# A change to a kernel

A Trainium2 kernel in Tile. Each change is traced through the code before it is run; then its result is given, and at the end why.

## The inputs

From the reference program:

~~~python
D_MODEL = 1024
BATCH = 1
SEQ = 2048
DEPTH = 1
HEAD_DIM = 64
FOX_HEADS = 8
SB_HEADS = 4
POOL_GROUPS = 4
POOL_WINDOWS = (2, 4, 8, 16)
POOL_GROUP_DIM = 64
FOX_W = FOX_HEADS * HEAD_DIM
SB_W = SB_HEADS * HEAD_DIM
POOL_W = POOL_GROUPS * POOL_GROUP_DIM
D_MIX = FOX_W + POOL_W + SB_W
Q_BLOCK = 128
EPS = 1e-6
NEG = -1e30
IN_SPLITS = (
    FOX_W, FOX_W, FOX_W, FOX_W,
    FOX_HEADS,
    POOL_W, POOL_W,
    SB_W, SB_W, SB_W, SB_W,
)
D_IN = sum(IN_SPLITS)
kernel_name = "hybrid_fox_pool_stickbreak_parallel_heads"
_drawn_inputs = setup_inputs
def setup_inputs(seed: int = 0) -> dict:
    key = jax.random.key(seed)
    ks = jax.random.split(key, 10)
    x = jax.random.normal(ks[0], (BATCH, SEQ, D_MODEL), jnp.float32)
    norm_g = 1.0 + 0.02 * jax.random.normal(ks[1], (DEPTH, D_MODEL), jnp.float32)
    w_in = jax.random.normal(ks[2], (DEPTH, D_MODEL, D_IN), jnp.float32) * D_MODEL ** -0.5
    b_f = jax.random.uniform(ks[3], (DEPTH, FOX_HEADS), jnp.float32, 1.0, 4.0)
    q_norm_g = 1.0 + 0.02 * jax.random.normal(ks[4], (DEPTH, HEAD_DIM), jnp.float32)
    k_norm_g = 1.0 + 0.02 * jax.random.normal(ks[5], (DEPTH, HEAD_DIM), jnp.float32)
    w_pool = jax.random.normal(ks[6], (DEPTH, POOL_GROUPS, POOL_GROUP_DIM, POOL_GROUP_DIM), jnp.float32) * POOL_GROUP_DIM ** -0.5
    pool_scale = 1.0 + 0.02 * jax.random.normal(ks[7], (DEPTH, POOL_W), jnp.float32)
    w_out = jax.random.normal(ks[8], (DEPTH, D_MIX, D_MODEL), jnp.float32) * D_MIX ** -0.5
    return {"x": x, "norm_g": norm_g, "w_in": w_in, "b_f": b_f, "q_norm_g": q_norm_g,
            "k_norm_g": k_norm_g, "w_pool": w_pool, "pool_scale": pool_scale, "w_out": w_out}
def setup_inputs(seed=0):
    import zlib
    import numpy as np
    out = dict(_drawn_inputs(seed))
    spreads = {}
    factors = {'norm_g': 5.034, 'q_norm_g': 8.0, 'k_norm_g': 8.0, 'pool_scale': 8.0}
    for name, (base, spread) in spreads.items():
        noise = np.random.default_rng([zlib.crc32(name.encode()), seed]).standard_normal(out[name].shape)
        drawn = base * np.exp(spread * noise) if base else spread * noise
        out[name] = __import__('jax').numpy.asarray(drawn.astype(out[name].dtype))
    for name, factor in factors.items():
        out[name] = (out[name] * factor).astype(out[name].dtype)
    return out
~~~

## The kernel

This version passes the check below. Parts that the changes do not touch are left out, as marked.

~~~python
import math
from contextlib import ExitStack, nullcontext
import concourse.bass as bass
import concourse.tile as tile
from concourse import mybir
from concourse._compat import with_exitstack
from concourse.masks import make_identity
F32 = mybir.dt.float32
F16 = mybir.dt.float16
BF16 = mybir.dt.bfloat16
AF = mybir.ActivationFunctionType
ALU = mybir.AluOpType
AX = mybir.AxisListType
PSUM = bass.MemoryType.PSUM
DRAM = bass.MemoryType.DRAM
P = 128
KT = 8
D = 1024
HD = 64
NH = 4
EPS = 1e-06
HS = 1024.0
WS = 32768.0
QS = 4096.0
PS = 16384.0
BS = 1024.0
NEG = -2.0 ** 120
LB = 5
SPD = 6
KPD = 2
MXD = 0
GTD = 0
BAL = 1
GR4 = 0
GR2 = 1
QSB = 2
SWE = 'vv'
KCE = 'v'
SCD = 5
M5 = 2
FE = 's'
OMS = 'g'
WLO = 'v'
XLO = 'v'
HSQ = 0
HAT = 0
HPV = 0
MAN = 0
HSC = 0
HFI = 0
HNM = 0
HGT = 0
HLG = 0
HLW = 0
HSP = 0
PJ = 4
SPB = 'sp'
RW = 13
CUN = 8
LEAD = 10
DEPTH = 3
TB = 4
PB = 5
FHIA = 'sv'
FHIB = 'ssv'
FLO = 'gg'
SHI = 'v'
SLO = 'gg'
SA = 'vvvg'
LX = 3
PAT = [5, 7, 9, 10, 11, 12, 12, 12, 13, 14, 14, 14, 15, 15, 15, 15]
XTRA = 29
LEAD0 = 19
LEADS = {0: 21, 1: 10, 2: 10, 3: 11, 4: 10, 5: 10, 6: 10, 7: 6, 8: 6, 9: 9, 10: 16, 11: 12, 12: 16, 13: 17, 14: 23, 15: 19, 16: 16, 17: 14, 18: 10, 19: 21, 20: 18, 21: 10, 22: 7, 23: 8, 24: 9, 25: 8, 26: 21, 27: 15, 28: 14, 29: 23, 30: 18, 31: 27, 32: 24, 33: 23, 34: 12, 35: 12, 36: 9, 37: 10, 38: 5, 39: 0, 40: 0, 41: 3, 42: 13, 43: 8, 44: 4, 45: 6, 46: 9}
VB = 5
GB = 1
XD = 9
HQ = 'yyyyyyyy'
HF = 3
OG = 'g'
OGN = 0
LAH = (1, 1, 1, 3, 2)
XB = 2
HPX = (0, 0, 0, 0, 0)
QB4 = 'y'
QW = 'y'
QPARK = 's'
QLX = 's'
QGAT = 'y'
QCD = 'g'
QSPR = 'y'
QMIX = 'y'
QOL = 'y'
QOR = 'y'
QOUT = 'y'
PN = 8
MN = 0
ML = 0
OA = 0
IA = (15,)
IB = (0, 15)
IS = (0, 15)
IO = (0,)
# ... lines 104 to 110 left out
PBK = 4
CU0 = 2
LTA = (16, 16, 20)
LTB = (16, 16, 20)
LTS = (10, 10, 10)
KB = 5
QB = 1
QNB = 1
QTB = 3
WINDOWS = (2, 4, 8, 16)
@with_exitstack
def hybrid(ctx: ExitStack, tc, xN, w_in, w_pT, w_out, ng, b_f, qg, kg, w_pool, p_scale, bands, out):
    nc = tc.nc
    v, s, g, t, sy = nc.vector, nc.scalar, nc.gpsimd, nc.tensor, nc.sync
    S = xN.shape[0]
    NT = S // P
    CH = min(1024, S)
    const = ctx.enter_context(tc.tile_pool(name="const", bufs=1))
    wpl = ctx.enter_context(tc.tile_pool(name="wpl", bufs=KT))
    big = ctx.enter_context(tc.tile_pool(name="big", bufs=1))
    xp = ctx.enter_context(tc.tile_pool(name="xp", bufs=2))
    at = ctx.enter_context(tc.tile_pool(name="at", bufs=2))
    sm = ctx.enter_context(tc.tile_pool(name="sm", bufs=3))
    pj = ctx.enter_context(tc.tile_pool(name="pj", bufs=PJ, space=PSUM))
    ps = ctx.enter_context(tc.tile_pool(name="ps", bufs=2, space=PSUM))
    po = ctx.enter_context(tc.tile_pool(name="po", bufs=8 - 4 - PJ, space=PSUM)) if PJ < 4 else pj
    ot = "o" if PJ < 4 else "pj"
    def first(n):
        return tc.high_priority(offset=n) if n else nullcontext()
    def pick(pattern, k):
        return {"v": v, "g": g, "s": s}[pattern[k % len(pattern)]]
    def dq(k):
        return {"y": sy, "s": s, "g": g}[k]
    waiting = []
    def later(k, fn):
        if k:
            waiting.append([k, fn])
        else:
            fn()
    def tick(k=1):
        for w_ in waiting:
            w_[0] -= k
        due = [w_ for w_ in waiting if w_[0] <= 0]
        waiting[:] = [w_ for w_ in waiting if w_[0] > 0]
        for _, fn in due:
            fn()
    dr = ctx.enter_context(tc.tile_pool(name="dr", bufs=1, space=DRAM))
    mix = [dr.tile([P, D], F32, name=f"mix{j}", tag=f"mix{j}") for j in range(NT)]
    gat = [dr.tile([P, D], F32, name=f"gat{j}", tag=f"gat{j}") for j in range(NT)]
    xTd = [dr.tile([P, 2, KT, P], F16, name=f"xTd{j}", tag=f"xTd{j}") for j in range(NT)]
    cd = [dr.tile([8, P], F32, name=f"cd{j}", tag=f"cd{j}") for j in range(NT)]
    s.preload_act_table_set("natural_log_exp_and_others")
    ident = const.tile([P, P], F32, name="ident")
    make_identity(nc, ident)
    ones = const.tile([P, P], F32, name="ones")
    g.memset(ones, 1.0)
    tri = const.tile([P, P], F32, name="tri")
    g.affine_select(tri, ones, [[-1, P]], ALU.is_ge, 0.0, base=0, channel_multiplier=1)
    id16 = const.tile([P, P], BF16, name="id16")
    g.tensor_copy(id16, ident)
    zero = at.tile([P, P], BF16, name="zero", tag="oa")
    g.memset(zero, 0.0)
    cmask = const.tile([P, P], BF16, name="cmask")
    g.affine_select(cmask, zero, [[1, P]], ALU.is_ge, NEG, base=0, channel_multiplier=-1)
    ngt = const.tile([P, KT], F32, name="ngt")
    bft = const.tile([P, 8], F32, name="bft")
    qgt = const.tile([P, HD], F32, name="qgt")
    kgt = const.tile([P, HD], F32, name="kgt")
    gain = const.tile([P, HD], F32, name="gain")
    gmax = const.tile([P, 1], F32, name="gmax")
    ginv = const.tile([P, 1], F32, name="ginv")
    c1 = const.tile([P, 1], F32, name="c1")
    c1i = const.tile([P, 1], F32, name="c1i")
    def gains():
        v.tensor_tensor(gain, qgt, kgt, ALU.mult)
        v.tensor_reduce(gmax, gain, AX.X, ALU.max, apply_absolute_value=True)
        v.tensor_scalar(gmax, gmax, 1e-20, None, ALU.max, ALU.bypass)
        v.reciprocal(ginv, gmax)
        v.tensor_scalar(gain, gain, ginv[:, 0:1], None, ALU.mult, ALU.bypass)
        v.tensor_scalar(c1, gmax, 1.0 / (8.0 * QS * QS), None, ALU.mult, ALU.bypass)
        v.reciprocal(c1i, c1)
    tiny = const.tile([P, 1], F32, name="tiny")
    g.memset(tiny, 1e-30)
    nsum = const.tile([P, 8], F32, name="nsum")
    g.memset(nsum, 0.0)
    def rsqrt(y, a, n, tag):
        l_ = sm.tile([P, n], F32, name=f"l_{tag}", tag=f"rs{n}")
        s.activation(l_, a, AF.Ln)
        s.activation(y, l_, AF.Exp, scale=-0.5)
        q_ = sm.tile([P, n], F32, name=f"q_{tag}", tag=f"rs{n}")
        v.tensor_tensor(q_, y, y, ALU.mult)
        v.tensor_tensor(q_, q_, a, ALU.mult)
        v.tensor_scalar(q_, q_, -0.5, 1.5, ALU.mult, ALU.add)
        v.tensor_tensor(y, y, q_, ALU.mult)
    class Weights:
        def __init__(self, name, src, c0, widths, gains):
            self.name, self.src, self.c0, self.widths, self.gains = name, src, c0, widths, gains
            self.n = sum(widths)
            self.fa = const.tile([P, KT * len(widths)], F32, name=f"fa{name}")
            self.nf = KT * len(widths)
        def raw(self, kt, a, what):
            c = self.c0 + sum(self.widths[:a])
            wr = xp.tile([P, self.widths[a]], F32, name=f"{what}{self.name}_{kt}_{a}", tag="raw", bufs=LX)
            dq(QW).dma_start(wr, self.src[kt * P:(kt + 1) * P, c:c + self.widths[a]])
            return wr
        def measure(self, kt):
            for a, n in enumerate(self.widths):
                wr = self.raw(kt, a, "wm")
                junk = at.tile([P, n], BF16, name=f"jk{self.name}_{kt}_{a}", tag="pp", bufs=PB)
                acc = self.fa[:, a * KT + kt:a * KT + kt + 1]
                s.activation(junk, wr, AF.Square, scale=ngt[:, kt:kt + 1] if self.gains else 1.0, accum_out=acc)
        def scale(self):
            nm = self.name
            fs = sm.tile([P, 2], F32, name=f"fs{nm}", tag="fs", bufs=1)
            g.memset(fs, 0.0)
            v.tensor_reduce(fs[:, 0:1], self.fa[:, 0:self.nf], AX.X, ALU.add)
            pb = ps.tile([P, 1024], F32, name=f"pb{nm}", tag="sp") if SPB == "sp" else pj.tile([P, 512], F32, name=f"pb{nm}", tag="pj") if SPB == "pj" else po.tile([P, 512], F32, name=f"pb{nm}", tag=ot)
            t.matmul(pb[:, 0:2], ones, fs, start=True, stop=True)
            sw = const.tile([P, 1], F32, name=f"sw{nm}")
            s.activation(sw, pb[:, 0:1], AF.Ln, bias=tiny[:, 0:1])
            s.activation(sw, sw, AF.Exp, scale=-0.5)
            v.tensor_scalar(sw, sw, WS, None, ALU.mult, ALU.bypass)
            iw = const.tile([P, 1], F32, name=f"iw{nm}")
            v.reciprocal(iw, sw)
            ks = const.tile([P, KT], F32, name=f"ks{nm}")
# ... lines 236 to 254 left out
        def slots(self, kt, a):
            if a:
                return const.tile([P, 2, self.widths[a]], F16, name=f"w{self.name}_{kt}_{a}")
            return wpl.tile([P, 2, self.widths[a]], F16, name=f"w{self.name}_{kt}", tag="w")
        def fetch(self, kt):
            n = self.widths[0]
            if kt == 0:
                self.held = big.tile([P, KT, n], F32, name="held", tag="aux")
                self.heldf = sm.tile([P, KT, self.widths[1]], F32, name="heldf", tag="heldf", bufs=1)
                s.dma_start(self.heldf, self.src[:, self.c0 + n:self.c0 + self.n].rearrange("(k p) c -> p k c", p=P))
                self.raw = lambda kt, a, what: self.heldf[:, kt] if a else self.held[:, kt]
            sy.dma_start(self.held[:, kt], self.src[kt * P:(kt + 1) * P, self.c0:self.c0 + n])
        def weigh(self, kt, eng):
            held = self.held[:, kt]
            junk = at.tile([P, self.widths[0]], BF16, name=f"jh_{kt}", tag="L", bufs=LB) if eng is s else at.tile([P, self.widths[0]], BF16, name=f"jh_{kt}", tag="pp", bufs=PB)
            acc = self.fa[:, kt:kt + 1]
            if eng is s:
                s.activation(junk, held, AF.Square, scale=ngt[:, kt:kt + 1], accum_out=acc)
            else:
                v.tensor_tensor_reduce(junk, held, held, self.g2[:, kt:kt + 1], 0.0, ALU.mult, ALU.add, acc)
        def weigh_few(self):
            self.g2 = sm.tile([P, KT], F32, name="g2", tag="g2", bufs=1)
            v.tensor_tensor(self.g2, ngt, ngt, ALU.mult)
            jf = at.tile([P, KT, 8], F32, name="jf", tag="oa")
            v.tensor_tensor(jf, self.heldf, ngt.unsqueeze(2).broadcast_to([P, KT, 8]), ALU.mult)
            v.tensor_tensor(jf, jf, jf, ALU.mult)
            v.tensor_reduce(self.fa[:, KT:KT + 1], jf, AX.XY, ALU.add)
    def project(psum, x, w, a, c0, n):
        for kt in range(KT):
            wt = w.w[kt][a]
            for i, (xa, wa) in enumerate(((0, 0), (0, 1), (1, 0))):
                t.matmul(psum, x[:, xa, kt, :], wt[:, wa, c0:c0 + n], start=(kt == 0 and i == 0), stop=(kt == KT - 1 and i == 2))
            yield
    def project_few(psum, x, w):
        for kt in range(KT):
            wt = w.w[kt][1]
            n = w.widths[1]
            t.matmul(psum[:, 0:2 * n], x[:, 0, kt, :], wt, start=kt == 0, stop=False)
            t.matmul(psum[:, 0:n], x[:, 1, kt, :], wt[:, 0, :], start=False, stop=kt == KT - 1)
            yield
    def together(gens):
        for kt in range(KT):
            for gen in gens:
                next(gen)
                yield
    def pairs16(hi, lo, src, scale, eng=v):
        s.activation(hi, src, AF.Copy, scale=scale)
        eng.scalar_tensor_tensor(lo, src, scale, hi, ALU.mult, ALU.subtract)
    def rows_of(j):
        xn = xp.tile([P, D], F32, name=f"xn{j}", tag="raw", bufs=LX)
        sy.dma_start(xn, xN[j * P:(j + 1) * P, :])
        return xn
    def squares(j, xn):
        junk = at.tile([P, D], BF16, name=f"xj{j}", tag="pp", bufs=PB)
        ssq = sm.tile([P, 1], F32, name=f"ssq{j}", tag="ssq")
        s.activation(junk, xn, AF.Square, accum_out=ssq)
        return ssq
    def unit_of(j, ssq):
        v.tensor_scalar(ssq, ssq, 1.0 / D, EPS, ALU.mult, ALU.add)
        r = sm.tile([P, 1], F32, name=f"r{j}", tag="r")
        rsqrt(r, ssq, 1, f"x{j}")
        v.tensor_scalar(r, r, HS, None, ALU.mult, ALU.bypass)
        return r
    def make_x(j, rows=None):
        if rows is None:
            xn = rows_of(j)
            rows = xn, unit_of(j, squares(j, xn))
        xn, r = rows
        return transpose_rows(xn, r, f"x{j}", j)
    def transpose_rows(src, scale, tag, park=None):
        pp = at.tile([P, 2 * D], F16, name=f"pp{tag}", tag="pp", bufs=PB)
        pairs16(pp[:, 0:D], pp[:, D:2 * D], src, scale[:, 0:1], pick(XLO, park or 0))
        x = xp.tile([P, 2, KT, P], F16, name=f"xT{tag}", tag="xT", bufs=XB)
        sy.dma_start_transpose(x.rearrange("p a k t -> p (a k) t"), pp)
        if park is not None:
            keep_x(park, x)
        return x
    def keep_x(j, x):
        later(KPD, lambda: dq(QPARK).dma_start(xTd[j], x))
    def load_x(j, ph):
        x = xp.tile([P, 2, KT, P], F16, name=f"xT{ph}{j}", tag="xT", bufs=XB)
        dq(QLX).dma_start(x, xTd[j])
        return x
    def chunks(base):
        if S - base <= CH:
            return [(base, S)]
        cut = (base + (512 if base % 512 == 0 else 0)) // 512 * 512 + 512 if not BAL else (S - 512 if base >= S - 1536 else S - CH)
        cut = S - CH if not BAL else cut
        return [(base, cut), (cut, S)]
    def scores(h, qT, Kc, c0, c1_, tag, mask):
        sp = ps.tile([P, 1024], F32, name=f"sp{tag}", tag="sp")
        off = c0 % 512
        b = c0
        while b < c1_:
            e = min(c1_, (b // 512 + 1) * 512)
            m_ = mask and b == c0
            for a in range(2):
                t.matmul(sp[:, b - c0 + off:e - c0 + off], qT[:, a * NH + h, :], Kc[b // 512][:, h, b % 512:b % 512 + e - b], start=(a == 0), stop=(a == 1 and not m_))
            if m_:
                t.matmul(sp[:, off:off + P], id16, cmask, start=False, stop=True)
            b = e
        return sp[:, off:off + c1_ - c0]
    def group(n):
        return 4 if n <= GR4 * P else 2 if n <= GR2 * P else 1
    shared = {}
    def split_t(p32, n, tag, h, all_, hi_eng, lo_eng):
        G = group(all_)
        k = h % G
        if k == 0:
            shared["pp"] = at.tile([P, 2 * CH], F16, name=f"pp{tag}", tag="pp", bufs=PB)
            shared["tt"] = at.tile([P, 2 * CH // P, P], F16, name=f"tt{tag}", tag="tt", bufs=TB)
        if G == 1:
            pp, tt = shared.pop("pp"), shared.pop("tt")
        else:
            pp, tt = shared["pp"], shared["tt"]
        o_ = 2 * n * k
        hi, lo = pp[:, o_:o_ + n], pp[:, o_ + n:o_ + 2 * n]
        if hi_eng is s:
            s.copy(hi, p32)
        else:
            hi_eng.tensor_copy(hi, p32)
        lo_eng.tensor_tensor(lo, p32, hi, ALU.subtract)
        if k == G - 1:
            sy.dma_start_transpose(tt[:, :2 * n * G // P, :], pp[:, :2 * n * G])
        return tt[:, o_ // P:(o_ + 2 * n) // P]
    def pv(o, h, parts, Vc):
        first = True
        for n_, (c0, c1_, tt) in enumerate(parts):
            nb = (c1_ - c0) // P
            for b in range(nb):
                jj = c0 // P + b
                vt = Vc[jj // 4][:, jj % 4, h, :]
                last = n_ == len(parts) - 1 and b == nb - 1
                t.matmul(o[:, 0:P], tt[:, b, :], vt, start=first, stop=False)
                t.matmul(o[:, 0:HD], tt[:, nb + b, :], vt[:, 0:HD], start=False, stop=last)
                first = False
    def heads(ap):
        return ap.rearrange("p (h d) -> p h d", h=NH)
    placed, spread_, mixed = set(), set(), set()
    def stacks(tag, j, qsrc, ksrc, sc, Kc):
        st = at.tile([P, 2, NH, P], F16, name=f"st{tag}", tag="qs", bufs=QSB)
        pairs16(st[:, 0, :, 0:HD], st[:, 0, :, HD:P], heads(ksrc), sc)
        pairs16(st[:, 1, :, 0:HD], st[:, 1, :, HD:P], heads(qsrc), sc)
        qT = at.tile([P, 2 * NH, P], F16, name=f"qT{tag}", tag="qT", bufs=QTB)
        if j % 4 == 3:
            Kc[j // 4] = big.tile([P, NH, 512], F16, name=f"K{tag}", tag="K", bufs=KB)
        o_ = (j % 4) * P
        sy.dma_start_transpose(qT, st.rearrange("p a h d -> p (a h d)"))
        def place():
            pick(KCE, 0).tensor_copy(Kc[j // 4][:, :, o_:o_ + P], qT[:, 0:NH])
            for k in range(2):
                pick(SWE, k).tensor_copy(qT[k * HD:k * HD + HD, 0:NH], qT[HD - k * HD:P - k * HD, NH:2 * NH])
            placed.add(tag)
        later(SCD, place)
        return qT
    def values(ph, i, j, Vc, src):
        if i % 4 == 0:
            Vc[j // 4] = big.tile([P, 4, NH, P], F16, name=f"V{ph}_{i}", tag="V", bufs=VB)
        vt = Vc[j // 4][:, j % 4, :, :]
        pairs16(vt[:, :, 0:HD], vt[:, :, HD:P], heads(src), 1.0 / WS)
    ring = [0]
    def keep_gate(ph, i, j, src, iw, c):
        if ph == "p" or ph == "s" and i > 2:
            gt = phases[3].spare(ring[0] % 7)
            ring[0] += 1
        else:
            gt = at.tile([P, 256], F32, name=f"gt{ph}_{i}", tag="gt", bufs=GB)
        with first(HGT):
            s.activation(gt, src, AF.Copy, scale=iw[:, 0:1])
        later(GTD, lambda: dq(QGAT).dma_start(gat[j][:, c:c + 256], gt))
    class Fox:
        def __init__(self, ph, w, cols):
            self.ph, self.w, self.cols = ph, w, cols
            self.first = ph == "a"
            self.col = 0 if self.first else 256
            self.Vc = {}
            self.ctx = {}
            self.late = []
        def start(self):
            ph = self.ph
            self.Kc = {}
            iw = self.w.iw
            if not self.first:
                self.room()
            self.i2 = const.tile([P, 1], F32, name=f"i2{ph}")
            v.tensor_scalar(self.i2, iw, iw[:, 0:1], 1.0 / HD, ALU.mult, ALU.mult)
            self.iq = const.tile([P, 1], F32, name=f"iq{ph}")
            v.tensor_scalar(self.iq, iw, QS, None, ALU.mult, ALU.bypass)
            self.iv = const.tile([P, 1], F32, name=f"iv{ph}")
            v.tensor_scalar(self.iv, iw, WS, None, ALU.mult, ALU.bypass)
        def room(self):
            self.negc = big.tile([P, NH, S], F32, name=f"negc{self.ph}", tag="aux")
        def x(self, i):
            j = NT - 1 - i
            return make_x(j) if self.first else load_x(j, self.ph)
        def forget(self, i, j, x, cff):
            pf = pj.tile([P, 512], F32, name=f"pf{i}", tag="pj")
            for _ in project_few(pf, x, self.w):
                pass
            return pf, self.logs(i, pf)
        def logs(self, i, pf, scale=None):
            u = sm.tile([P, 8], F32, name=f"u{i}", tag="u")
# ... lines 457 to 461 left out
            e = sm.tile([P, 8], F32, name=f"e{i}", tag="e")
            s.activation(e, u, AF.Abs)
            s.activation(e, e, AF.Exp, scale=-1.0)
            w1 = sm.tile([P, 8], F32, name=f"w1{i}", tag="w1")
            v.tensor_scalar(w1, e, 1.0, None, ALU.add, ALU.bypass)
            lw = sm.tile([P, 8], F32, name=f"lw{i}", tag="lw")
# ... lines 468 to 471 left out
            nl = sm.tile([P, 8], F32, name=f"nl{i}", tag="nl")
# ... lines 473 to 475 left out
        def cumulate(self, i, j, pf, nl):
            t.matmul(pf[:, 64:72], tri, nl, start=True, stop=False)
            t.matmul(pf[:, 64:72], ones, nsum, start=False, stop=True)
            v.tensor_tensor(nsum, nsum, nl, ALU.add)
            cn = sm.tile([P, 8], F32, name=f"cn{i}", tag="cn")
            v.tensor_copy(cn, pf[:, 64:72])
            return pf, cn
        def rows(self, i, j, pf, cn):
            t.transpose(pf[0:8, 128:256], cn, ident)
            cr = sm.tile([8, P], F32, name=f"cr{i}", tag="cr")
            v.tensor_copy(cr, pf[0:8, 128:256])
            dq(QCD).dma_start(cd[j], cr)
        def begin(self, xn):
            self.pf0 = po.tile([P, 512], F32, name="pf0", tag=ot)
            self.both = ps.tile([P, 1024], F32, name="pqkv0", tag="sp")
            xt = ps.tile([P, 1024], F32, name="xt0", tag="sp")
            for kt in range(KT):
                t.transpose(xt[:, kt * P:(kt + 1) * P], xn[:, kt * P:(kt + 1) * P], ident)
            self.xg = at.tile([P, KT, P], F32, name="xg0", tag="tt", bufs=TB)
            v.tensor_tensor(self.xg, xt.rearrange("p (k b) -> p k b", k=KT), ngt.unsqueeze(2).broadcast_to([P, KT, P]), ALU.mult)
        def direct(self, kt):
            w = self.w
            edge = dict(start=kt == 0, stop=kt == KT - 1)
            t.matmul(self.pf0[:, 0:8], self.xg[:, kt], w.heldf[:, kt], **edge)
            for c in (0, 512):
                t.matmul(self.both[:, c:c + 512], self.xg[:, kt], w.held[:, kt, c:c + 512], **edge)
        def opened(self, r):
            j = NT - 1
            rr = sm.tile([P, 1], F32, name="r0", tag="r0", bufs=1)
            v.tensor_scalar(rr, r, 1.0 / HS, None, ALU.mult, ALU.bypass)
            f0 = sm.tile([P, 1], F32, name="f0", tag="f0", bufs=1)
            v.tensor_scalar(f0, r, self.w.sw[:, 0:1], None, ALU.mult, ALU.bypass)
            self.qkv0 = at.tile([P, 1024], F32, name="qkv0", tag="L", bufs=LB)
# ... lines 509 to 524 left out
        def second(self, x):
            w = self.w
            self.pf1 = pj.tile([P, 512], F32, name="pf1", tag="pj")
            self.both1 = ps.tile([P, 1024], F32, name="pqkv1", tag="sp")
            gens = [project_few(self.pf1, x, w)]
            gens += [project(self.both1[:, c:c + 512], x, w, 0, c, 512) for c in (0, 512)]
            for kt in range(KT):
                for gen in gens:
                    next(gen)
                yield
        def seconded(self):
            pqk, pvg = self.both1[:, 0:512], self.both1[:, 512:1024]
            nl = self.logs(1, self.pf1)
            self.late.append((self.pf1, nl, 1))
            self.normed(1, NT - 2, pqk)
            values(self.ph, 1, NT - 2, self.Vc, pvg[:, 0:256])
            keep_gate(self.ph, 1, NT - 2, pvg[:, 256:512], self.w.iw, 0)
        def belated(self, n):
            for k, (pf, nl, i) in enumerate(self.late):
                if n == CU0 + 2 * k:
                    self.pfc = self.cumulate(i, NT - 1 - i, pf, nl)
                elif n == CU0 + 2 * k + 1:
                    self.rows(i, NT - 1 - i, *self.pfc)
                    self.spread(NT - 1 - i)
                    if k == 1:
                        self.late = []
        def spread(self, j):
            h0 = 0 if self.first else NH
            blk = slice(j * P, (j + 1) * P)
            negc = self.negc
            def send():
                dq(QSPR).dma_start(negc[:, :, blk], cd[j][h0:h0 + NH, :].partition_broadcast(P))
                spread_.add(f"{self.ph}_{NT - 1 - j}")
            later(SPD, send)
        def proj(self, i, x):
            ph, w = self.ph, self.w
            j = NT - 1 - i
            cq, cv, cff = self.cols
            h0 = 0 if self.first else NH
            if self.first and i < 2:
                for _ in range(16):
                    yield
                return
            pqk = pj.tile([P, 512], F32, name=f"pqk{ph}_{i}", tag="pj")
            if i in (IA if self.first else IB):
                pvg = pj.tile([P, 512], F32, name=f"pvg{ph}_{i}", tag="pj")
                if cff is not None:
                    pf, nl = self.forget(i, j, x, cff)
                n = 0
                for _ in together([project(pqk, x, w, 0, cq, 512), project(pvg, x, w, 0, cv, 512)]):
                    n += 1
                    if n == 12 and cff is not None:
                        pf, cn = self.cumulate(i, j, pf, nl)
                    elif n == 15 and cff is not None:
                        self.rows(i, j, pf, cn)
                    yield
                self.normed(i, j, pqk)
                self.spread(j)
                values(ph, i, j, self.Vc, pvg[:, 0:256])
                keep_gate(ph, i, j, pvg[:, 256:512], w.iw, h0 * HD)
                return
            if cff is not None:
                with first(HLG):
                    pf, nl = self.forget(i, j, x, cff)
            n = 0
            for _ in project(pqk, x, w, 0, cq, 512):
                n += 1
                self.belated(n)
                if cff is not None:
                    if n == CUN:
                        pf, cn = self.cumulate(i, j, pf, nl)
                    elif n == RW:
                        self.rows(i, j, pf, cn)
                yield
            self.normed(i, j, pqk)
            pvg = pj.tile([P, 512], F32, name=f"pvg{ph}_{i}", tag="pj")
            for _ in project(pvg, x, w, 0, cv, 512):
                n += 1
                if n == RW and cff is not None:
                    self.rows(i, j, pf, cn)
                yield
            self.spread(j)
            values(ph, i, j, self.Vc, pvg[:, 0:256])
            keep_gate(ph, i, j, pvg[:, 256:512], w.iw, h0 * HD)
        def normed(self, i, j, pqk):
            for _ in self.stages(i, j, pqk):
                pass
        def stages(self, i, j, pqk):
            ph = self.ph
            qn = at.tile([P, 512], F32, name=f"qn{ph}_{i}", tag="qn", bufs=QNB)
            s.activation(qn, pqk, AF.Square)
            ss = sm.tile([P, 8], F32, name=f"ss{ph}_{i}", tag="ss")
            yield
            v.tensor_reduce(ss, qn.rearrange("p (h d) -> p h d", d=HD), AX.X, ALU.add)
            v.tensor_scalar(ss, ss, self.i2[:, 0:1], EPS, ALU.mult, ALU.add)
            f = sm.tile([P, 8], F32, name=f"f{ph}_{i}", tag="f")
            rsqrt(f, ss, 8, f"qk{ph}_{i}")
            yield
            v.tensor_scalar(f, f, self.iq[:, 0:1], None, ALU.mult, ALU.bypass)
            v.tensor_tensor(qn.rearrange("p (h d) -> p h d", d=HD), pqk.rearrange("p (h d) -> p h d", d=HD),
                            f.unsqueeze(2).broadcast_to([P, 2 * NH, HD]), ALU.mult)
            g.tensor_tensor(heads(qn[:, 256:512]), heads(qn[:, 256:512]), gain.unsqueeze(1).broadcast_to([P, NH, HD]), ALU.mult)
            yield
            self.ctx[i] = stacks(f"{ph}_{i}", j, qn[:, 0:256], qn[:, 256:512], 1.0, self.Kc)
        def qk(self, i, h):
            ph, negc = self.ph, self.negc
            j = NT - 1 - i
            qT = self.ctx[i]
            cs = list(chunks(j * P))
            n_ = len(cs)
            mm = sm.tile([P, 2], F32, name=f"mm{ph}_{i}_{h}", tag="mm")
            ls = []
            for a, (c0, c1_) in enumerate(cs):
                tag = f"{ph}_{i}_{h}_{a}"
                sp = scores(h, qT, self.Kc, c0, c1_, tag, a == 0)
                lt = at.tile([P, CH], F32, name=f"L{tag}", tag="L", bufs=LB)
                lt = lt[:, :c1_ - c0]
                with first(HSP):
                    v.tensor_tensor_reduce(lt, sp, negc[:, h, c0:c1_], c1[:, 0:1], 4 * NEG if a == 0 else mm[:, a - 1:a],
                                           ALU.add, ALU.max, mm[:, a:a + 1])
                ls.append(lt)
            nm = sm.tile([P, 1], F32, name=f"nm{ph}_{i}_{h}", tag="nm")
            v.tensor_scalar(nm, mm[:, n_ - 1:n_], -1.0, math.log(PS), ALU.mult, ALU.add)
            if h == 0:
                self.la = sm.tile([P, 2, NH], F32, name=f"la{ph}_{i}", tag="la")
            la = self.la
            parts = []
            for a, (c0, c1_) in enumerate(cs):
                s.activation(ls[a], ls[a], AF.Exp, bias=nm[:, 0:1], accum_out=la[:, a, h:h + 1])
                tt = split_t(ls[a], c1_ - c0, f"{ph}_{i}_{h}_{a}", h, S - j * P, pick(FHIA if ph == "a" else FHIB, h + a), pick(FLO, h + a))
                parts.append((c0, c1_, tt))
            return parts, (la, n_)
        def weighted(self, i, sums):
            la, n_ = sums
            if n_ == 2:
                v.tensor_tensor(la[:, 0], la[:, 0], la[:, 1], ALU.add)
            rl = sm.tile([P, NH], F32, name=f"rl{self.ph}_{i}", tag="rl")
            v.reciprocal(rl, la[:, 0])
            v.tensor_scalar(rl, rl, self.iv[:, 0:1], None, ALU.mult, ALU.bypass)
            pick(OMS, 0).tensor_tensor(heads(self.om), heads(self.om), rl.unsqueeze(2).broadcast_to([P, NH, HD]), ALU.mult)
        def pv(self, i, h, parts, rl):
            j = NT - 1 - i
            if h == 0:
                self.om = at.tile([P, 256], F32, name=f"om{self.ph}_{i}", tag="om")
            self.finish(self.om, h, parts, f"{self.ph}_{i}_{h}")
            if h == NH - 1:
                self.weighted(i, rl)
                c = self.col
                om = self.om
                def send():
                    dq(QMIX).dma_start(mix[j][:, c:c + 256], om)
                    mixed.add((self.ph, j))
                later(MXD, send)
        def finish(self, om, h, parts, tag):
            o = po.tile([P, 512], F32, name=f"o{tag}", tag=ot)
            pv(o, h, parts, self.Vc)
            v.tensor_reduce(om[:, h * HD:(h + 1) * HD], o[:, 0:P].rearrange("p (a d) -> p d a", a=2), AX.X, ALU.add)
    class Stick(Fox):
        def __init__(self, w):
            self.ph, self.w = "s", w
            self.Vc, self.ctx, self.late = {}, {}, []
            self.first = False
            self.col = 768
        def start(self):
            iw = self.w.iw
            self.Kc = {}
            self.c2 = const.tile([P, 1], F32, name="c2")
            v.tensor_scalar(self.c2, iw, iw[:, 0:1], WS * WS / 8.0, ALU.mult, ALU.mult)
            self.nc2 = const.tile([P, 1], F32, name="nc2")
            v.tensor_scalar(self.nc2, self.c2, -1.0, None, ALU.mult, ALU.bypass)
            self.io = const.tile([P, 1], F32, name="io")
            v.tensor_scalar(self.io, iw, WS / PS, None, ALU.mult, ALU.bypass)
        def proj(self, i, x):
            w = self.w
            j = NT - 1 - i
            pqk = pj.tile([P, 512], F32, name=f"pqks_{i}", tag="pj")
            if i in IS:
                pvg = pj.tile([P, 512], F32, name=f"pvgs_{i}", tag="pj")
                yield from together([project(pqk, x, w, 0, 0, 512), project(pvg, x, w, 0, 512, 512)])
            else:
                yield from project(pqk, x, w, 0, 0, 512)
            qT = stacks(f"s_{i}", j, pqk[:, 0:256], pqk[:, 256:512], 1.0 / WS, self.Kc)
            if i not in IS:
                pvg = pj.tile([P, 512], F32, name=f"pvgs_{i}", tag="pj")
                yield from project(pvg, x, w, 0, 512, 512)
            values("s", i, j, self.Vc, pvg[:, 0:256])
            keep_gate("s", i, j, pvg[:, 256:512], w.iw, 768)
            self.ctx[i] = qT
        def qk(self, i, h):
            j = NT - 1 - i
            qT = self.ctx[i]
            parts = []
            rprev = None
            for a, (c0, c1_) in enumerate(chunks(j * P)):
                tag = f"s_{i}_{h}_{a}"
                n = c1_ - c0
                sp = scores(h, qT, self.Kc, c0, c1_, tag, False)
                beta = at.tile([P, CH], F32, name=f"be{tag}", tag="L", bufs=LB)
                s.activation(beta[:, :n], sp, AF.Sigmoid, scale=self.c2[:, 0:1])
                rr = at.tile([P, CH + 1], F32, name=f"rr{tag}", tag="L", bufs=LB)
                gg = rr[:, 1:n + 1]
                s.activation(gg, sp, AF.Sigmoid, scale=self.nc2[:, 0:1])
                if a == 0:
                    g.affine_select(beta[:, 0:P], beta[:, 0:P], [[1, P]], ALU.is_gt, 0.0, base=0, channel_multiplier=-1)
                    g.affine_select(gg[:, 0:P], gg[:, 0:P], [[1, P]], ALU.is_gt, 1.0, base=0, channel_multiplier=-1)
                if rprev is None:
                    g.memset(rr[:, 0:1], PS)
                    init = PS
                else:
                    g.tensor_copy(rr[:, 0:1], rprev)
                    init = rprev
                v.tensor_tensor_scan(gg, gg, gg, init, ALU.mult, ALU.bypass)
                rprev = rr[:, n:n + 1]
                pick(SA, h + a).tensor_tensor(beta[:, :n], beta[:, :n], rr[:, 0:n], ALU.mult)
                tt = split_t(beta[:, :n], n, tag, h, S - j * P, pick(SHI, h + a), pick(SLO, h + a))
                parts.append((c0, c1_, tt))
            return parts, None
        def weighted(self, i, sums):
            s.activation(self.om, self.om, AF.Copy, scale=self.io[:, 0:1])
    class Pool:
        ph = "p"
        def __init__(self, w):
            self.w = w
            self.px = {}
        def x(self, i):
            return load_x(NT - 1 - i, "p")
        def fold(self, kt):
            w = self.w
            if kt == 0:
                self.wq = const.tile([P, 2, P], F32, name="wq")
                dq(QB4).dma_start(self.wq, w_pool)
                self.wts = []
                for k in range(2):
                    self.wts.append(big.tile([P, D], F32, name=f"wpT{k}", tag="KV"[k], bufs=(KB, VB)[k]))
                    dq(QW).dma_start(self.wts[k], w_pT[k])
                self.folded = []
            pq = pj.tile([P, 512], F32, name=f"pq{kt}", tag="pj")
            for k in range(2):
                t.matmul(pq[:, k * P:(k + 1) * P], self.wts[k][:, kt * P:(kt + 1) * P], self.wq[:, k, :], start=True, stop=True)
            fq = at.tile([P, 256], F32, name=f"fq{kt}", tag="fq", bufs=2)
            if FE[kt % len(FE)] == "s":
                s.copy(fq, pq[:, 0:256])
            else:
                v.tensor_copy(fq, pq[:, 0:256])
            self.folded.append(dr.tile([P, 256], F32, name=f"wf{kt}", tag=f"wf{kt}"))
            dq(QMIX).dma_start(self.folded[kt], fq)
            def raw(kt, a, what):
                wr = xp.tile([P, 512], F32, name=f"{what}p_{kt}", tag="raw", bufs=LX)
                dq(QW).dma_start(wr[:, 0:256], self.folded[kt])
                dq(QW).dma_start(wr[:, 256:512], w.src[kt * P:(kt + 1) * P, w.c0 + 256:w.c0 + 512])
                return wr
            w.raw = raw
        def fetch(self):
            self.bt = self.aux[:, 8192:10240].rearrange("p (a k b) -> p a k b", a=4, k=4)
            self.pst = self.aux[:, 10752:11264].bitcast(F32)
            dq(QB4).dma_start(self.aux[:, 8192:10240].rearrange("p (a b) -> p a b", a=16), bands)
            dq(QB4).dma_start(self.pst, p_scale.partition_broadcast(P))
        def start(self):
            iw = self.w.iw
            v.tensor_scalar(self.pst, self.pst, iw[:, 0:1], WS / BS, ALU.mult, ALU.mult)
        def proj(self, i, x):
            w = self.w
            j = NT - 1 - i
            pp = pj.tile([P, 512], F32, name=f"pp_{i}", tag="pj")
            n = 0
            for _ in project(pp, x, w, 0, 0, 512):
                n += 1
                if n == PN and i > 0:
                    self.pool(i - 1)
                yield
            o_ = 11264 + 512 * (i % 3)
            pxh, pxl = self.aux[:, o_:o_ + 256], self.aux[:, o_ + 256:o_ + 512]
            pairs16(pxh, pxl, pp[:, 0:256], 1.0 / WS)
            keep_gate("p", i, j, pp[:, 256:512], w.iw, 512)
            self.px[i] = (pxh, pxl)
        def spare(self, k):
            o_ = 12800 + 512 * k
            return self.aux[:, o_:o_ + 512].bitcast(F32)
        def pool(self, i):
            pxh, pxl = self.px[i]
            if i:
                prh, prl = self.px[i - 1]
                terms = ((pxh, 0), (pxl, 0), (prh, 1), (prl, 1))
            else:
                terms = ((pxh, 2), (pxl, 2), (pxh, 3))
            j = NT - 1 - i
            po_ = pj.tile([P, 512], F32, name=f"po_{i}", tag="pj")
            for k in range(4):
                kc = slice(k * HD, (k + 1) * HD)
                for n, (px, b) in enumerate(terms):
                    t.matmul(po_[:, kc], self.bt[:, b, k, :], px[:, kc], start=n == 0, stop=n == len(terms) - 1)
            ym = at.tile([P, 256], F32, name=f"ym_{i}", tag="om")
            v.tensor_tensor(ym, po_[:, 0:256], self.pst, ALU.mult)
            def send():
                dq(QMIX).dma_start(mix[j][:, 512:768], ym)
                mixed.add(("p", j))
            later(MXD, send)
    class Out:
        ph = "o"
        def __init__(self, w):
            self.w = w
            self.sc = {}
        def start(self):
            pass
        def x(self, i):
            tick(1 << 30)
            j = NT - 1 - i
            assert all((p_, j) in mixed for p_ in "absp")
            mt = xp.tile([P, D], F32, name=f"mt_{i}", tag="raw", bufs=LX)
            dq(QOL).dma_start(mt, mix[j])
            gt = at.tile([P, D], F32, name=f"go_{i}", tag="L", bufs=LB)
            dq(QOL).dma_start(gt, gat[j])
            sg = at.tile([P, D], F32, name=f"sg_{i}", tag="L", bufs=LB)
            s.activation(sg, gt, AF.Sigmoid)
            pick(OG, 0 if i < OGN else 1).tensor_tensor(mt, mt, gt, ALU.mult)
            mx = sm.tile([P, 1], F32, name=f"mx_{i}", tag="mx")
            v.tensor_tensor(mt, mt, sg, ALU.mult)
            v.tensor_reduce(mx, mt, AX.X, ALU.max, apply_absolute_value=True)
            v.tensor_scalar(mx, mx, 1e-30, None, ALU.max, ALU.bypass)
            inv = sm.tile([P, 1], F32, name=f"inv_{i}", tag="inv")
            v.reciprocal(inv, mx)
            v.tensor_scalar(inv, inv, WS, None, ALU.mult, ALU.bypass)
            un = sm.tile([P, 1], F32, name=f"un_{i}", tag="un", bufs=4)
            v.reciprocal(un, inv)
            v.tensor_tensor(un, un, self.w.iw, ALU.mult)
            self.sc[i] = un
            return transpose_rows(mt, inv, f"m{i}")
        def proj(self, i, x):
            j = NT - 1 - i
            xn = at.tile([P, D], F32, name=f"xr_{i}", tag="L", bufs=LB)
            dq(QOR).dma_start(xn, xN[j * P:(j + 1) * P, :])
            un = self.sc.pop(i)
            if i in IO:
                prs = [pj.tile([P, 512], F32, name=f"pr_{i}_{k}", tag="pj") for k in range(2)]
                yield from together([project(prs[k], x, self.w, 0, k * 512, 512) for k in range(2)])
            for k in range(2):
                if i in IO:
                    pr = prs[k]
                else:
                    pr = pj.tile([P, 512], F32, name=f"pr_{i}_{k}", tag="pj")
                    yield from project(pr, x, self.w, 0, k * 512, 512)
                c = slice(k * 512, (k + 1) * 512)
                v.scalar_tensor_tensor(xn[:, c], pr, un[:, 0:1], xn[:, c], ALU.mult, ALU.add)
                if i == NT - 1:
                    dq(QOUT).dma_start(out[j * P:(j + 1) * P, c], xn[:, c])
            if i < NT - 1:
                dq(QOUT).dma_start(out[j * P:(j + 1) * P, :], xn)
    ws = [Weights("a", w_in, 0, [1024, 8], True), Weights("b", w_in, 1032, [1024], True),
          Weights("s", w_in, 2056, [1024], True),
          Weights("p", w_in, 3080, [512], True), Weights("o", w_out, 0, [1024], False)]
    phases = [Fox("a", ws[0], (0, 512, 0)), Fox("b", ws[1], (0, 512, None)), Stick(ws[2]), Pool(ws[3]), Out(ws[4])]
    def load_weights(n):
        w = ws[n]
        if n == 3:
            aux = big.tile([P, 16384], F16, name="auxp", tag="aux")
            phases[3].aux = aux
            wp = aux[:, 0:8192].rearrange("p (k a n) -> p k a n", k=KT, a=2)
            for _ in w.load(lambda kt, a: wp[:, kt]):
                pass
            phases[3].fetch()
        else:
            for _ in w.load(w.slots):
                pass
    NA = 3
    SEG = (16, 16, 16, 8, 16)
# ... lines 890 to 899 left out
    def need_x(u):
        while made[0] <= min(u, len(units) - 1):
            n, i = units[made[0]]
            with tc.high_priority(offset=HPX[n]):
                xs[made[0]] = phases[n].x(i)
            made[0] += 1
    def tail():
        yield
        phases[3].pool(NT - 1)
        yield
    def with_tail(gen):
        tl = tail()
        for n, _ in enumerate(gen):
            if n % 3 == 1:
                next(tl, 0)
            yield
    def projections():
        for u, (n, i) in enumerate(units):
            need_x(u + (2 if units[u + 2:u + 3] == [(4, 0)] and OA else LAH[n]))
            if i == 0 and n:
                phases[n].start()
            gen = phases[n].proj(i, xs.pop(u, None))
            yield from with_tail(gen) if (n, i) == (4, 0) else gen
            if i == NT - 1 and n < 3:
                with first(HLW):
                    load_weights((1, 2, 4)[n])
            if n == 2 and i == 1:
                load_weights(3)
    def opening():
        w, ph = ws[0], phases[0]
        w.nf = KT + 1
        last, prev, third = NT - 1, NT - 2, NT - 3
        with tc.manual_schedule():
            x0 = rows_of(last)
            s.dma_start(ngt, ng)
            for kt in range(KT):
# ... lines 936 to 940 left out
            s.dma_start(kgt, kg.partition_broadcast(P))
            s0 = squares(last, x0)
            ph.begin(x0)
            w.weigh(0, s)
            w.weigh_few()
            r0 = unit_of(last, s0)
            w.weigh(1, s)
            s1 = squares(prev, x1)
# ... lines 949 to 958 left out
            for kt in range(KT):
                if kt == PBK:
                    w.scale()
                ph.direct(kt)
            ph.start()
# ... lines 964 to 977 left out
        for k in (1, 2):
            keep_x(NT - 1 - k, xs[k])
        make_x(last, (x0, r0))
    stream = projections()
    done = [0]
    def advance(k):
        while done[0] <= k:
            if next(stream, 0) == 0:
                done[0] = 1 << 30
                tick(1 << 30)
                return
            done[0] += 1
            tick()
    pending = []
    def drain(n):
        while len(pending) > n:
            ph_, i_, h_, parts, sc = pending.pop(0)
            with first(HPV):
                ph_.pv(i_, h_, parts, sc)
# ... lines 997 to 1035 left out
    cur, prev, first = (np.zeros((P, 4, P), np.float32) for _ in range(3))
# ... lines 1037 to 1044 left out
    cur, prev, first = cur * np.float32(BS), prev * np.float32(BS), first * np.float32(BS)
    hi = first.astype(np.float16)
    lo = (first - hi.astype(np.float32)).astype(np.float16)
    return np.concatenate([cur.astype(np.float16), prev.astype(np.float16), hi, lo], axis=1)
def _columns():
    import numpy as np
    r = np.arange
    fq, fk, fv, fg, ff = (r(0, 512), r(512, 1024), r(1024, 1536), r(1536, 2048), r(2048, 2056))
    px, pg = r(2056, 2312), r(2312, 2568)
    sb = r(2568, 3592)
    a, b = slice(0, 256), slice(256, 512)
    return np.concatenate([fq[a], fk[a], fv[a], fg[a], ff, fq[b], fk[b], fv[b], fg[b], sb, px, pg])
def kernel(**inputs):
# ... lines 1058 to 1061 left out
    S = a["x"].shape[1]
# ... lines 1063 to 1081 left out
    for name, arr in arrays.items():
        arr = np.ascontiguousarray(arr)
        feed[f"in_{name}_dram"] = arr
        args.append(nc.dram_tensor(f"in_{name}_dram", arr.shape, mybir.dt.from_np(arr.dtype), kind="ExternalInput").ap())
    args.append(nc.dram_tensor("out_0_dram", (S, D), F32, kind="ExternalOutput").ap())
# ... lines 1087 to 1091 left out
~~~

## The check

Each version is built for the chip and then run in the instruction-level simulator with its race detector on. The run must end, and the outputs must be finite and agree with the reference within bounds. A version can fail by a data race, a semaphore race, a deadlock, NaN or inf, wrong values, a read of memory that it has not written, or a refusal by the build. The simulator fills memory that was never written with NaN and refuses most reads of bytes that still belong to an earlier tile. Tile gives a tile its slot at its first write; tiles of one tag take their slots in the order in which the code first writes them, while other ready work may be reordered; a deadlock over slots is found when the kernel is built. The race detector takes semaphore waits and drains, with what follows from them, as order. Queue order serves between TensorE's matmuls and transposes, except in the row-tile case below; on another engine it does not order a compute instruction's write after an earlier compute instruction's read, whatever the distance. It also counts as data races, when nothing orders them, two engines on one PSUM bank and 32-partition quadrant, reads included; two matmuls from different row tiles of one tiling mode into one bank and quadrant; and two Pool instructions in which different Q7 cores both read or both write the same 16 partitions, the cores being counted from each operand's start partition. A wait on an engine's compute instruction covers its earlier compute instructions. Most reads of SBUF or PSUM bytes last written under another tensor's name are refused, padding included.

## Change 1, to the kernel above

~~~diff
--- before.py
+++ after.py
@@ -25,7 +25,7 @@
 PS = 16384.0
 BS = 1024.0
 NEG = -2.0 ** 120
-LB = 5
+LB = 4
 SPD = 6
 KPD = 2
 MXD = 0
@@ -64,9 +64,8 @@
 FHIA = 'sv'
 FHIB = 'ssv'
 FLO = 'gg'
-SHI = 'v'
+SHI = 's'
 SLO = 'gg'
-SA = 'vvvg'
 LX = 3
 PAT = [5, 7, 9, 10, 11, 12, 12, 12, 13, 14, 14, 14, 15, 15, 15, 15]
 XTRA = 29
@@ -685,15 +684,49 @@
             self.Vc, self.ctx, self.late = {}, {}, []
             self.first = False
             self.col = 768
+            self.vr, self.own = {}, {}
         def start(self):
             iw = self.w.iw
             self.Kc = {}
-            self.c2 = const.tile([P, 1], F32, name="c2")
-            v.tensor_scalar(self.c2, iw, iw[:, 0:1], WS * WS / 8.0, ALU.mult, ALU.mult)
             self.nc2 = const.tile([P, 1], F32, name="nc2")
-            v.tensor_scalar(self.nc2, self.c2, -1.0, None, ALU.mult, ALU.bypass)
+            v.tensor_scalar(self.nc2, iw, iw[:, 0:1], -WS * WS / 8.0, ALU.mult, ALU.mult)
             self.io = const.tile([P, 1], F32, name="io")
-            v.tensor_scalar(self.io, iw, WS / PS, None, ALU.mult, ALU.bypass)
+            v.tensor_scalar(self.io, iw, 2.0 * WS / PS, None, ALU.mult, ALU.bypass)
+            self.nio = const.tile([P, 1], F32, name="nio")
+            v.tensor_scalar(self.nio, iw, -WS / PS, None, ALU.mult, ALU.bypass)
+            sel = const.tile([P, 3, P], F16, name="sel")
+            m = at.tile([P, 3, P], F32, name="selm", tag="L", bufs=LB)
+            g.memset(m, 0.0)
+            g.affine_select(m[:, 0], m[:, 0], [[-1, P]], ALU.not_equal, 0.5, base=0, channel_multiplier=1)
+            g.affine_select(m[:, 0], m[:, 0], [[-1, P]], ALU.not_equal, -0.5, base=1, channel_multiplier=1)
+            g.affine_select(m[:, 1], m[:, 1], [[-1, P]], ALU.not_equal, -0.5, base=1 - P, channel_multiplier=1)
+            g.affine_select(m[:, 2], m[:, 2], [[0, P]], ALU.not_equal, 1.0, base=1 - P, channel_multiplier=1)
+            v.tensor_copy(sel, m)
+            self.sel = sel
+        def steps(self, i, j):
+            vt = self.vr[i]
+            pd = pj.tile([P, 512], F32, name=f"pd_{i}", tag="pj")
+            def times(out, terms):
+                for n, (m, x) in enumerate(terms):
+                    t.matmul(out, self.sel[:, m], x, start=n == 0, stop=n == len(terms) - 1)
+            hi, lo = vt[:, :, 0:HD], vt[:, :, HD:P]
+            times(pd[:, 0:256], ((0, hi), (0, lo)))
+            if i == 0:
+                times(pd[:, 256:512], ((2, hi), (2, lo)))
+                self.last = const.tile([P, 256], F32, name="vlast")
+                s.activation(self.last, pd[:, 256:512], AF.Copy, scale=self.nio[:, 0:1])
+            else:
+                up = self.vr.pop(i - 1)
+                uh, ul = up[:, :, 0:HD], up[:, :, HD:P]
+                times(pd[:, 256:512], ((0, uh), (0, ul), (1, hi), (1, lo)))
+                q = j + 1
+                if q // 4 not in self.Vc:
+                    self.Vc[q // 4] = big.tile([P, 4, NH, P], F16, name=f"Vs_{i}", tag="V", bufs=VB)
+                wt = self.Vc[q // 4][:, q % 4]
+                pairs16(wt[:, :, 0:HD], wt[:, :, HD:P], heads(pd[:, 256:512]), 1.0)
+            own = at.tile([P, NH, P], F16, name=f"vo_{i}", tag="vo", bufs=3)
+            pairs16(own[:, :, 0:HD], own[:, :, HD:P], heads(pd[:, 0:256]), 1.0)
+            self.own[i] = own
         def proj(self, i, x):
             w = self.w
             j = NT - 1 - i
@@ -707,40 +740,65 @@
             if i not in IS:
                 pvg = pj.tile([P, 512], F32, name=f"pvgs_{i}", tag="pj")
                 yield from project(pvg, x, w, 0, 512, 512)
-            values("s", i, j, self.Vc, pvg[:, 0:256])
+            vt = at.tile([P, NH, P], F16, name=f"vr_{i}", tag="fq", bufs=2)
+            pairs16(vt[:, :, 0:HD], vt[:, :, HD:P], heads(pvg[:, 0:256]), 1.0 / WS)
+            self.vr[i] = vt
             keep_gate("s", i, j, pvg[:, 256:512], w.iw, 768)
+            self.steps(i, j)
             self.ctx[i] = qT
         def qk(self, i, h):
             j = NT - 1 - i
             qT = self.ctx[i]
             parts = []
             rprev = None
+            if h == 0:
+                self.left = sm.tile([P, NH], F32, name=f"left_{i}", tag="left")
             for a, (c0, c1_) in enumerate(chunks(j * P)):
                 tag = f"s_{i}_{h}_{a}"
                 n = c1_ - c0
                 sp = scores(h, qT, self.Kc, c0, c1_, tag, False)
-                beta = at.tile([P, CH], F32, name=f"be{tag}", tag="L", bufs=LB)
-                s.activation(beta[:, :n], sp, AF.Sigmoid, scale=self.c2[:, 0:1])
                 rr = at.tile([P, CH + 1], F32, name=f"rr{tag}", tag="L", bufs=LB)
                 gg = rr[:, 1:n + 1]
                 s.activation(gg, sp, AF.Sigmoid, scale=self.nc2[:, 0:1])
-                if a == 0:
-                    g.affine_select(beta[:, 0:P], beta[:, 0:P], [[1, P]], ALU.is_gt, 0.0, base=0, channel_multiplier=-1)
+                if rprev is None:
                     g.affine_select(gg[:, 0:P], gg[:, 0:P], [[1, P]], ALU.is_gt, 1.0, base=0, channel_multiplier=-1)
-                if rprev is None:
                     g.memset(rr[:, 0:1], PS)
                     init = PS
                 else:
-                    g.tensor_copy(rr[:, 0:1], rprev)
+                    v.tensor_copy(rr[:, 0:1], rprev)
                     init = rprev
                 v.tensor_tensor_scan(gg, gg, gg, init, ALU.mult, ALU.bypass)
                 rprev = rr[:, n:n + 1]
-                pick(SA, h + a).tensor_tensor(beta[:, :n], beta[:, :n], rr[:, 0:n], ALU.mult)
-                tt = split_t(beta[:, :n], n, tag, h, S - j * P, pick(SHI, h + a), pick(SLO, h + a))
+                tt = split_t(rr[:, 0:n], n, tag, h, S - j * P, pick(SHI, h + a), pick(SLO, h + a))
                 parts.append((c0, c1_, tt))
-            return parts, None
-        def weighted(self, i, sums):
-            s.activation(self.om, self.om, AF.Copy, scale=self.io[:, 0:1])
+            g.tensor_copy(self.left[:, h:h + 1], rprev)
+            return parts, self.left
+        def pv(self, i, h, parts, left):
+            j = NT - 1 - i
+            if h == 0:
+                self.o = po.tile([P, 512], F32, name=f"os_{i}", tag=ot)
+            o = self.o[:, h * HD:(h + 1) * HD]
+            first = True
+            for n_, (c0, c1_, tt) in enumerate(parts):
+                nb = (c1_ - c0) // P
+                for b in range(nb):
+                    jj = c0 // P + b
+                    vt = self.own[i][:, h] if jj == j else self.Vc[jj // 4][:, jj % 4, h, :]
+                    last = n_ == len(parts) - 1 and b == nb - 1
+                    t.matmul(o, tt[:, b, :], vt[:, 0:HD], start=first, stop=False)
+                    t.matmul(o, tt[:, b, :], vt[:, HD:P], start=False, stop=False)
+                    t.matmul(o, tt[:, nb + b, :], vt[:, 0:HD], start=False, stop=last)
+                    first = False
+            if h == NH - 1:
+                om = at.tile([P, 256], F32, name=f"oms_{i}", tag="om")
+                g.tensor_tensor(heads(om), heads(self.last), left.unsqueeze(2).broadcast_to([P, NH, HD]), ALU.mult)
+                v.scalar_tensor_tensor(om, self.o[:, 0:256], self.io[:, 0:1], om, ALU.mult, ALU.add)
+                self.own.pop(i)
+                c = self.col
+                def send():
+                    dq(QMIX).dma_start(mix[j][:, c:c + 256], om)
+                    mixed.add((self.ph, j))
+                later(MXD, send)
     class Pool:
         ph = "p"
         def __init__(self, w):
@@ -832,7 +890,7 @@
             assert all((p_, j) in mixed for p_ in "absp")
             mt = xp.tile([P, D], F32, name=f"mt_{i}", tag="raw", bufs=LX)
             dq(QOL).dma_start(mt, mix[j])
-            gt = at.tile([P, D], F32, name=f"go_{i}", tag="L", bufs=LB)
+            gt = at.tile([P, D], F32, name=f"go_{i}", tag="tt", bufs=TB)
             dq(QOL).dma_start(gt, gat[j])
             sg = at.tile([P, D], F32, name=f"sg_{i}", tag="L", bufs=LB)
             s.activation(sg, gt, AF.Sigmoid)
~~~

### Trace

1. The diff, hunk by hunk.
   - `LB` goes 5 to 4: tag "L".
   - `SHI` becomes 's' (stick splits only) and `SA`, used for the `beta` product, is removed.
   - `Stick.start`: `c2` goes; `nio`, `sel` [128,3,128] F16 and `selm` in "L" come; `io` doubles.
   - `steps`: PSUM tile `pd_i` ("pj"), `vlast`, the `Vc` blocks ("V") and `own` ("vo", 3 buffers).
   - `proj`: `vr_i` in "fq" (2 buffers) replaces `values`.
   - `qk`: `beta` and its product go; `left` [128,4] comes.
   - `pv`: one `os_i` PSUM tile for four heads, with `om` formed at the end.
   - `Out.x`: `gt` moves from "L" to "tt".

2. Is the algebra right? Let `rr[k]` be PS times the product of `gg[0..k-1]`. The old weight is `rr[k]*(1-gg[k])`, or `rr[k]-rr[k+1]`, and it is 0 where the mask puts 1.0 in `gg`. Summed against v this gives `rr[0]v[0] + sum_{k>=1} rr[k](v[k]-v[k-1]) - rr[n]v[n-1]`. The new code needs half-differences, a doubled `io`, and a negative end term.

3. The selectors. `affine_select` with `not_equal` keeps unequal places and fills the equal ones. Plane 0: p=c gets 0.5, and p+1=c gets -0.5, so the matmul gives row c `0.5v[c]-0.5v[c-1]`, and row 0 gives `0.5v[0]`. Plane 1: p-c-127=0 only at p=127, c=0, value -0.5. Plane 2: p=127 in every column, value 1.0, which broadcasts the last row. All are exact in F16.

4. First trips. i=0, j=15: `own[0]` is the difference without a predecessor, right for a chunk starting at 1920; `vlast` = v[2047]/WS units times `-iw*WS/PS`. i=1, j=14: `up` is block 15, and plane 1 with block 14 supplies -0.5v[1919] at row 0 of block 15; `q=15`, `Vc[3]` is created. i=5, j=10, q=11 creates `Vc[2]`. i=15, j=0, q=1 fills slot 1 of `Vc[0]`. Slot 0 of `Vc[0]` is never written. Is it read? `self.own[i][:, h] if jj == j` takes block 0 from `own`, so no.

5. The chunk join. At a=1, `v.tensor_copy(rr[:, 0:1], rprev)` places the running product at the new first column, and the matrix at that block holds the cross-block difference. `left` takes `rprev` after the last chunk, which always ends at S=2048, so `vlast` is right for every i. For query row 127 of block 15 the result cancels only up to rounding: equal `rr` values of 16384 are exact in F16, and the differences carry about 2^-22 relative, leaving an error near 1e-6 of v. Small against the row. Magnitudes do not grow, since a half-difference is at most max |v|.

6. PSUM. `os_i` holds four 64-column groups. Each head's `start=True` clears the written bits of the whole bank, as the Trainium skill's PSUM page says, but not the data. Heads run h=0..3 and each group has stopped before the next starts, so no partial sum is overwritten. `pd_i` likewise finishes columns 0..255 before its second group. Its readers are ScalarE and VectorE on a single tile, whose same-bank accesses Tile serializes. Banks stay 4 for "pj" plus 2x2 for "sp".

7. Operands. `scalar_tensor_tensor(om, self.o..., io, om)` has one PSUM tensor input. The Pool operations `left` and `om` touch SBUF only. The moving operand `vt[:, :, 0:HD]` is [128,4,64] into a 256-column output; `project_few` already gives a [P,2,8] operand to a 16-column output, so unequal ranks with equal counts build. Stationary `sel[:, m]` is F16 128x128. Output is F32.

8. Tag "fq": sequence fq0..fq7, vr0, vr1, vr2, because `fold` runs before Stick's first projection. vr1 stays live until `steps(2)`, which needs vr2. Would vr2 wait on vr1? Slots come from a free pool: vr0 is free after `steps(1)`, and vr2 can take its slot. That closes the question. Both shapes are 1024 bytes.

9. Tag "vo": `own(i+2)` is written at the end of proj i+2, and `own(i-1)` lives to `pv(i-1,3)`, at most `DEPTH` = 3 heads late. The leads for units 32 on are at most 24, under two 16-step projections, though the driver using them is not printed. So i-1, i and i+1 likely fit three slots. `os_i` keeps one of four "pj" slots through four heads; the projections' tiles are transient and do not depend on it except through `own` three blocks later. No cycle is visible.

10. Tag "L" with 4: Fox holds two `lt` per head, Stick at most two `rr`, Out `sg` and `xr`, `selm` is 1536 bytes and brief. `go_i` in "tt" is 4096 bytes, the size of a `tt` tile, and it is filled only after the `mixed` assertion, so what it needs was emitted earlier. Tag "V" keeps the order wpT1, s0, s1: s0 moves from i=0 to i=1, still after `fold` has made wpT1.

11. Space, per partition. Weights 32768, K 20480, V 20480, aux 32768, raw 12288, xT 8192, pp 20480, L 5x4128=20640, tt 16384, qs 4096, qT 6144, and qn, gt, fq, om, oa 7680: 202400. Printed const about 5312, sm about 3776: 211488 before. Change: -4128 -32 (c2) +3072 +768 +1024 +32 +96 = +832, giving 212320 against about 208 KiB. It fits by about 500 bytes on printed lines; `load`, `logs`, `opened` and `opening` are partly left out and may add small tiles.

12. Order and removed work. `beta`'s sigmoid, mask and product go along with their only consumer. `rr` is written by GpSimd (the mask and column 0 in the first chunk), ScalarE, and VectorE (column 0 in a later chunk, and the scan), then read by ScalarE `s.copy`, GpSimd `lo` and `left`, and VectorE for the next chunk; each through the tile itself, so Tile emits the waits. `vr`, `own`, `last` and `left` are each written before their first read in code order. The local `first` in `pv` shadows the helper harmlessly. `drain` passes the captured `left` tile, and three "left" buffers cover the lag.

13. Weighing. No certain fault appears. The riskiest new access is `vr1` kept in "fq" until `steps(2)`, closed by the slot of vr0 being free after `steps(1)`; next are the tight space total and the unseen driver lead. The forecast is a pass.

Verdict before the run: it passes the check (chance of passing: 77 in 100).

### Result

The version deadlocked.

~~~text
DeadlockException: Deadlock detected!
Tile sps_15_3_0_15249 (needed by I-15250, InstMatmult from kernel.py::351) is waiting for a slot of tag 'sp' of pool 'ps' (bufs=2); all of that tag's slots are held by sps_15_2_0_15081, sps_15_2_1_15098.
Tile go_2_14951 (needed by I-14952, InstDMACopy from kernel.py::894) is waiting for a slot of tag 'tt' of pool 'at' (bufs=4); all of that tag's slots are held by tts_15_0_0_14740, tts_15_0_1_14754, tts_15_1_0_14903, tts_15_1_1_14917.
Tile mt_5_15504 (needed by I-15505, InstDMACopy from kernel.py::892) is waiting for a slot of tag 'raw' of pool 'xp' (bufs=3); all of that tag's slots are held by mt_2_14949, mt_3_15172, mt_4_15379.
Tile os_15_15322 (needed by I-15323, InstMatmult from kernel.py::788) is waiting for a slot of tag 'pj' of pool 'pj' (bufs=4); all of that tag's slots are held by pr_0_0_15022, pr_0_1_15023, pr_1_0_15196, pr_1_1_15303.
If the tiles on a line above must be live at the same time, raise bufs= for their tag or give some of them another tag.
  line 1145, in kernel: with tile.TileContext(nc, schedule_with_timeline_sim=True) as tc:
~~~

## Trying a fix

`go_2` (14951) waits for tag "tt", whose four slots `tts_15_0_0` to `tts_15_1_1` keep until `pv` of block 15 reads them. Those matmuls write `os_15`, which waits for "pj", held by `pr_0_0` to `pr_1_1`. `pr_0_*` are freed by the `scalar_tensor_tensor` into `xr_0`, an "L" tile. Before it in code order comes `sg_2`, whose sigmoid reads `go_2`; the order of first writes in "L" keeps `xr_0` behind it. The ring is closed. `mt_5` and `sps_15_3_0` are consequences. The change set it off by giving `gt` the tag "tt". One repair is to load `gt` without a slot that `pv` frees. A larger `TB` costs 4096 bytes a slot, with about 500 left; tag "L" costs none, and `LB` stays 4.

~~~diff
--- before.py
+++ after.py
@@ -891,5 +891,5 @@
             mt = xp.tile([P, D], F32, name=f"mt_{i}", tag="raw", bufs=LX)
             dq(QOL).dma_start(mt, mix[j])
-            gt = at.tile([P, D], F32, name=f"go_{i}", tag="tt", bufs=TB)
+            gt = at.tile([P, D], F32, name=f"go_{i}", tag="L", bufs=LB)
             dq(QOL).dma_start(gt, gat[j])
             sg = at.tile([P, D], F32, name=f"sg_{i}", tag="L", bufs=LB)
~~~

Before `xr_0`, "L" now serves `go_2` and `sg_2`, freed by two products with `mt_2`. The older `rr` tiles of heads 0 and 1 are freed by splits whose transposes already have their "tt" slots. So `xr_0` arrives, `pr_0_*` go, and `os_15` gets a slot. The space total is unchanged. The risk is four "L" slots for `rr`, `go`, `sg` and `xr` together, and a race or value fault that the deadlock hid; a pass is more likely. Chance of passing: 77 in 100.

The patched version passed the check.

The run confirms that taking `go_i` out of "tt" removes the deadlock, and that four "L" slots are enough in this build; the order inside the ring was not tested by itself, and the patched version was not run on a chip. The margin of about 500 bytes that ruled out a larger `TB` counted printed lines only. The patch cures the fault by reverting one line. It gives up only the relief of "L", where `go_i` again shares slots with `rr`, `sg` and `xr`. Creating `xr_i` before the prefetch is another place, untested.

## Why change 1 failed

Tiles of one tag are first written in code order, so an "L" tile whose first write needs a blocked load also holds back the later tiles of "L", although they need nothing from that load. The four "tt" slots that the message names are freed only by the delayed matmuls of `pv`. Before the change `go_i` was in "L", whose `beta` tiles are freed by the copies of `split_t` into "pp", a tag of five slots, and whose `rr` tiles are freed by the product with `beta` and the reads of the next chunk. The load therefore did not wait directly for `pv`.

On a chip. The build stops while the instructions are being ordered, so no program exists and nothing reaches a chip.

The trace in hindsight. Step 10 went wrong. It let `go_i` into "tt" because it is "filled only after the `mixed` assertion, so what it needs was emitted earlier". The assertion `all((p_, j) in mixed for p_ in "absp")` covers only the row block that `x(i)` loads. For `go_2` that is j=13, while heads of Stick block i=15 had still to go through `pv`. `LAH` is 3 for Pool and 2 for Out, so `need_x` has called `x(2)` before `proj(0)` is advanced. Two heads of two chunks are enough to fill the four "tt" slots.

Step 9 followed `os_i` but called the projections' tiles transient, independent of it "except through `own`". The `pr` tiles need `xr_i` from "L", and that dependence leads back to `pv`. Following both ends of each tag that Stick and Out share would have exposed the risk.

Step 8 examined "fq" for the same kind of cycle, and the message names no tile of that tag. Four "L" slots, which step 10 also weighed, held in the patched version even with `go_i` among them.

To carry over. When a prefetched tile moves to a tag whose slots only a delayed consumer frees, follow that consumer's own slot needs through every shared tag, counting the rule that tiles of one tag are first written in code order. An assertion about the prefetched row's inputs says nothing about who holds the slots.
